# A change to a kernel

A Trainium2 kernel in Tile. Each change is traced through the code before it is run; then its result is given, and at the end why.

## The inputs

From the reference program:

~~~python
D_MODEL = 1024
BATCH = 1
SEQ = 512
DEPTH = 2
MEM_LEN = 256
GRID_W = 64
CHUNK = 128
Q_BLOCK = 128
EPS = 1e-6
GM_GROUPS = 4
GM_GROUP_DIM = 128
GM_WIDTH = GM_GROUPS * GM_GROUP_DIM
HEAD_DIM = 64
N_Q_HEADS = 8
N_KV_HEADS = 2
Q_PER_KV = N_Q_HEADS // N_KV_HEADS
ATT_WIDTH = N_Q_HEADS * HEAD_DIM
KV_WIDTH = N_KV_HEADS * HEAD_DIM
ROPE_THETA = 10000.0
MIX_WIDTH = GM_WIDTH + ATT_WIDTH
IN_WIDTH = 2 * GM_WIDTH + ATT_WIDTH + 2 * KV_WIDTH
SPLITS = (GM_WIDTH, 2 * GM_WIDTH, 2 * GM_WIDTH + ATT_WIDTH, 2 * GM_WIDTH + ATT_WIDTH + KV_WIDTH)
X_HEADS = 4
X_HEAD_DIM = D_MODEL // X_HEADS
N_EXPERTS = 16
EC_FACTOR = 2
EXPERT_FF = 1024
kernel_name = 'hybrid_gmlp_gqa_ec_encoder'
_drawn_inputs = setup_inputs
def setup_inputs(seed: int = 0) -> dict:
    key = jax.random.key(seed)
    ks = jax.random.split(key, 24)
    def nrm(k, shape, scale):
        return jax.random.normal(k, shape, jnp.float32) * scale
    def gain(k, shape):
        return 1.0 + 0.05 * jax.random.normal(k, shape, jnp.float32)
    L, D = DEPTH, D_MODEL
    return {
        'x': nrm(ks[0], (BATCH, SEQ, D), 1.0),
        'mem': nrm(ks[1], (BATCH, MEM_LEN, D), 1.0),
        'mix_norm_g': gain(ks[2], (L, D)),
        'w_in': nrm(ks[3], (L, D, IN_WIDTH), D ** -0.5),
        'gm_v_norm_g': gain(ks[4], (L, GM_WIDTH)),
        'gm_w_s': nrm(ks[5], (L, GM_GROUPS, CHUNK, CHUNK), CHUNK ** -0.5),
        'gm_b_s': gain(ks[6], (L, GM_GROUPS, CHUNK)),
        'q_norm_g': gain(ks[7], (L, HEAD_DIM)),
        'k_norm_g': gain(ks[8], (L, HEAD_DIM)),
        'branch_norm_g': gain(ks[9], (L, 2, GM_WIDTH)),
        'w_out': nrm(ks[10], (L, MIX_WIDTH, D), MIX_WIDTH ** -0.5),
        'xattn_norm_g': gain(ks[11], (L, D)),
        'mem_norm_g': gain(ks[12], (D,)),
        'xattn_w_q': nrm(ks[13], (L, D, D), D ** -0.5),
        'xattn_w_kv': nrm(ks[14], (L, D, 2 * D), D ** -0.5),
        'xattn_w_o': nrm(ks[15], (L, D, D), D ** -0.5),
        'ffn_norm_g': gain(ks[16], (L, D)),
        'w_router': nrm(ks[17], (L, D, N_EXPERTS), D ** -0.5),
        'w_gate': nrm(ks[18], (L, N_EXPERTS, D, EXPERT_FF), D ** -0.5),
        'w_up': nrm(ks[19], (L, N_EXPERTS, D, EXPERT_FF), D ** -0.5),
        'w_down': nrm(ks[20], (L, N_EXPERTS, EXPERT_FF, D), EXPERT_FF ** -0.5),
        'final_norm_g': gain(ks[21], (D,)),
    }
def setup_inputs(seed=0):
    import zlib
    import numpy as np
    out = dict(_drawn_inputs(seed))
    spreads = {}
    factors = {'xattn_norm_g': 5.971, 'mem_norm_g': 5.861, 'ffn_norm_g': 2.703}
    for name, (base, spread) in spreads.items():
        noise = np.random.default_rng([zlib.crc32(name.encode()), seed]).standard_normal(out[name].shape)
        drawn = base * np.exp(spread * noise) if base else spread * noise
        out[name] = jnp.asarray(drawn.astype(out[name].dtype))
    for name, factor in factors.items():
        out[name] = (out[name] * factor).astype(out[name].dtype)
    return out
~~~

## The kernel

This version passes the check below. Parts that the changes do not touch are left out, as marked.

~~~python
from collections import deque
import functools
import itertools
import math
from contextlib import ExitStack
import numpy as np
import concourse.bass as bass
import concourse.mybir as mybir
F32 = mybir.dt.float32
F32R = mybir.dt.float32r
I32 = mybir.dt.int32
BF16 = mybir.dt.bfloat16
# ... lines 13 to 16 left out
P = 128
D = 1024
S = 512
L = 2
M = 256
TT = S // P
KD = D // P
NE = 16
CAP = 64
# ... lines 26 to 28 left out
class Packed:
    def __init__(self):
        self.specs, self.used = [], 0
    def piece(self, ap, name, lead, k0, kw, c0, cw, experts=None, inner=False):
        ne = 1 if experts is None else len(experts)
        n = P * ne * kw * cw
        at = self.used
        self.used += n
        self.specs.append((at, name, lead, k0, kw, c0, cw, experts, inner))
        v = ap[at:at + n].rearrange("(p n) -> p n", p=P)
        if experts is None:
            return v.rearrange("p (k c) -> p k c", k=kw)
        if inner:
            return v.rearrange("p (k e c) -> p k e c", k=kw, e=ne)
        return v.rearrange("p (e k c) -> p e k c", e=ne, k=kw)
    def filled(self, g):
        out = np.empty(self.used, np.float32)
        for at, name, lead, k0, kw, c0, cw, experts, inner in self.specs:
            w = g[name][lead[0]]
            if experts is None:
                for i in lead[1:]:
                    w = w[i]
                b = w[k0 * P:(k0 + kw) * P, c0:c0 + cw].reshape(kw, P, cw).transpose(1, 0, 2)
            else:
                b = np.stack([w[e][k0 * P:(k0 + kw) * P, c0:c0 + cw].reshape(kw, P, cw) for e in experts])
# ... lines 54 to 56 left out
class InOrder:
    def __init__(self, tc):
        self.tc, self.strict, self.last = tc, False, None
    def __call__(self, ins):
        if self.strict and self.last is not None:
            self.tc.add_manual_dep(ins.ins, self.last.ins.name, mybir.DependencyInfo(
                mybir.DependencyClass.NoSync, mybir.DependencyReason.DATA), reason="in order")
        self.last = ins
        return ins
def build(tc, a, out, packed):
    nc = tc.nc
    te = InOrder(tc)
    es = ExitStack()
    ent = es.enter_context
    def pool(stack, name, bufs=1, **kw):
# ... lines 72 to 83 stand in the diff
    def bank(tag):
        return ps.tile([P, 512], F32, name=tag, tag=tag, bufs=4 if tag == "acc" else 2)
    turn = [0]
# ... lines 87 to 100 stand in the diff
        return packed.piece(a["packed"], w[0], w[1:], k0, kw, c0, cw, experts, inner)
    latest = [None]
    def split_ps(p, hi, lo, col=None):
        if col is None:
            first = nc.scalar.activation(hi, p, AF.Copy)
            nc.vector.tensor_tensor(lo, p, hi.bitcast(F32), op=ALU.subtract)
        else:
            first = nc.scalar.activation(hi, p, AF.Copy, scale=col)
            nc.vector.scalar_tensor_tensor(lo, p, col, hi.bitcast(F32), op0=ALU.mult, op1=ALU.subtract)
        latest[0] = first
        return first
# ... lines 112 to 115 left out
    def sumsq(dst, src, n):
        j = wk.tile([P, 512], BF16, name="junk", bufs=1)
        return nc.scalar.activation(j[:, 0:n], src, AF.Square, accum_out=dst)
    def rstd_from(dst, ssq, n, more=None):
        sh = list(ssq.shape)
        w = max(math.prod(sh[1:]), TT)
        if len(sh) == 2:
            v, t = (wk.tile([P, w], F32, name=nm, tag=f"{nm}{w}")[:, 0:sh[1]] for nm in ("nv", "nt"))
        else:
            v, t = (wk.tile(sh, F32, name=nm, tag=f"{nm}{w}") for nm in ("nv", "nt"))
        vec = nc.vector
        if more is None:
            vec.tensor_scalar(v, ssq, n * EPS, None, op0=ALU.add)
        else:
            vec.scalar_tensor_tensor(v, ssq, n * EPS, more, op0=ALU.add, op1=ALU.add)
# ... lines 131 to 142 left out
    def warm(n, after):
        p = bank("acc")
        for _ in range(n):
# ... lines 146 to 148 left out
    def half_sumsq(ssq, t, half, src=None):
        return sumsq(ssq[:, half, t:t + 1], (x if src is None else src)[:, t, half * 512:(half + 1) * 512], 512)
# ... lines 151 to 156 left out
    x = base.tile([P, TT, D], F32, name="x")
# ... lines 158 to 164 left out
    earlier, slots = rkc[:, 0:P], rkc[:, P:]
    wrt = base.tile([P, KD, L * NE], F32, name="wrt")
# ... lines 167 to 171 left out
    idle = pair.tile([P, P], F32, name="idle", tag="x")
# ... lines 173 to 176 left out
    for _ in range(8):
# ... lines 178 to 181 left out
    def x_transposed(hs, t, halves=(0, 1), tag=None):
        for half in halves:
            p = bank(tag) if tag else bank2()
            for kk in range(4):
                k = half * 4 + kk
                te(nc.tensor.transpose(p[:, tsl(kk)], x[:, t, tsl(k)], ident))
            p3 = p.rearrange("p (k s) -> p k s", k=4)
            last = split_ps(p3, hs[half][0][:, :, tsl(t)], hs[half][1][:, :, tsl(t)])
        return last
    aT_turn, aTp = [0], [None]
# ... lines 192 to 198 stand in the diff
        for k0 in range(0, nk, kp):
            wt = load(piece(w, r0 + k0, kp, c0, width), kp, width)
            yield from split_w(wp, wt, k0, gain)
    def split_w(wp, wt, k0, gain=None):
        kp, width = wt.shape[1], wt.shape[2]
        n = 512 // width
        for s0 in range(0, kp, n):
            hi = wp.tile([P, n, width], F32R, name="wh", tag="wh")
            lo = wp.tile([P, n, width], F32R, name="wl", tag="wl")
            for i in range(n):
                split_ps(wt[:, s0 + i], hi[:, i], lo[:, i],
                         None if gain is None else col(gain[0], gain[1], k0 + s0 + i))
            yield [(k0 + s0 + i, hi[:, i], lo[:, i]) for i in range(n)]
    def tok_group(wp, tag, aT, src, c0, width, evac, gain=None, post=None, mids=(), by=None, parts=None):
        mids = list(mids)
        banks = [bank(tag) if tag else bank2() for _ in range(TT)]
        nk = src[2]
        def mm(part, t):
            for k, wh, wl in part:
                h, lo = aT[k // 4]
                mm3(banks[t][:, 0:width], h[:, k % 4, tsl(t)], lo[:, k % 4, tsl(t)], wh, wl, k == 0, k == nk - 1)
        held = []
        for part in parts or stream(wp, src, c0, width, gain):
            if post is not None and part[-1][0] >= nk - 2 * len(part):
# ... lines 223 to 236 left out
            if mids:
                for _ in range(-(-len(mids) // ((by or nk - 2) - part[-1][0]))):
                    f = mids.pop(0)
                    if f is not None:
                        f()
        for t in range(TT):
# ... lines 243 to 251 stand in the diff
        for t in range(2):
            for half in range(2):
                half_sumsq(ssm, t, half, mem)
        rstd_from(rm, ssm[:, 0], D, ssm[:, 1])
    def mem_scaled(mem, eng):
        for t in range(2):
            eng.tensor_scalar(mem[:, t], mem[:, t], rm[:, t:t + 1], None, op0=ALU.mult)
    def mem_turned(mem, mTs, k2):
        p = bank2()
        for i in range(2):
            for t in range(2):
                te(nc.tensor.transpose(p[:, tsl(i * 2 + t)], mem[:, t, tsl(2 * k2 + i)], ident))
        for i in range(2):
            k = 2 * k2 + i
            split_ps(p[:, i * M:(i + 1) * M], mTs[0][:, k], mTs[1][:, k], col(C_MEM, 0, k))
    def kv_stream(wp, l, q):
        return stream(wp, (("xattn_w_kv", l), 0, KD), q * 512, 512)
    def k_group(wp, n, mTs, KT, parts):
        ac = [bank("acc") for _ in range(4)]
        for part in parts:
            for k, wh, wl in part:
                for c in range(4):
                    mm3(ac[c][:, 0:M], wh[:, tsl(c)], wl[:, tsl(c)], mTs[0][:, k], mTs[1][:, k], k == 0, k == KD - 1)
        for c in range(4):
            nc.scalar.copy(KT[:, n * 4 + c], ac[c][:, 0:M])
    def v_group(wp, n, mTs, V, parts):
        ac = [bank("acc") for _ in range(2)]
        for part in parts:
            for k, wh, wl in part:
                for c in range(2):
                    mm3(ac[c], mTs[0][:, k, tsl(c)], mTs[1][:, k, tsl(c)], wh, wl, k == 0, k == KD - 1)
        for c in range(2):
            nc.scalar.copy(V[:, c, n * 512:(n + 1) * 512], ac[c])
    class Final:
# ... lines 286 to 295 stand in the diff
            sumsq(self.ssq[i][:, t:t + 1], x[:, t, c0:c0 + cw], cw)
            if i == 2 and t in (0, TT - 1):
                self.scale(0 if t == 0 else 1, t + 1)
        def scale(self, t0, t1):
            if t0 == 0:
                for t in range(2):
                    nc.gpsimd.tensor_tensor(self.o[t][:, 0:768], x[:, t, 0:768], self.fg[:, 0:768], op=ALU.mult)
# ... lines 303 to 305 left out
            rstd_from(self.r[:, ts], s01, D, self.ssq[2][:, ts])
            for t in range(t0, t1):
                o, r, c = self.o[t], self.r[:, t:t + 1], 0
                if t < 2:
                    c = 768
                    nc.scalar.activation(o[:, 0:c], o[:, 0:c], AF.Copy, scale=r)
                nc.vector.scalar_tensor_tensor(o[:, c:], x[:, t, c:], r, self.fg[:, c:], op0=ALU.mult, op1=ALU.mult)
                nc.sync.dma_start(out.rearrange("(t p) d -> p t d", p=P)[:, t], o)
    for l in range(L):
# ... lines 315 to 321 stand in the diff
        s1 = ExitStack()
        at = pool(s1, f"at{l}")
        ahead = l > 0
        hT, (ssq, rx) = (hT_next, x_next) if ahead else ([aT_pair("a")], x_stats())
        hT.append(aT_pair("a"))
        kv_w = [load(piece(("w_in", l), 0, 4, 1536, 256), 4, 256)]
# ... lines 328 to 330 left out
        kv_w.append(load(piece(("w_in", l), 4, 4, 1536, 256), 4, 256))
        if l == 0:
# ... lines 333 to 336 left out
            for i in range(L):
                nc.gpsimd.tensor_tensor(wr4[:, i], wr4[:, i], cols[:, C_FFN + 8 * i:C_FFN + 8 * i + 8][:, :, None]
                                        .broadcast_to([P, KD, NE]), op=ALU.mult)
# ... lines 340 to 351 left out
        w_in = (("w_in", l), 0, KD)
# ... lines 353 to 357 left out
        def qk_in(src, dst, nh, i, t, ssq):
            r = rx[:, t:t + 1]
            s3 = src.rearrange("p (h d) -> p h d", h=nh)
# ... lines 361 to 375 left out
        def kv_evac(t, b):
            qk_in(b[:, 0:P], kd[:, t], 2, 1, t, sq[:, t, 8:10])
            nc.scalar.activation(vv[:, t], b[:, P:M], AF.Copy, scale=rx[:, t:t + 1])
        banks = [bank2() for _ in range(TT)]
        parts = [[], []]
        def kv_split(half):
            for part in split_w(wp, kv_w[half], half * 4, gmix):
                parts[half] += part
        if ahead:
            kv_split(0)
        def kv_mm(half, t):
            if not parts[half]:
                kv_split(half)
            for k, wh, wl in parts[half]:
                h, lo = hT[half]
                mm3(banks[t][:, 0:256], h[:, k % 4, tsl(t)], lo[:, k % 4, tsl(t)], wh, wl, k == 0, k == KD - 1)
# ... lines 392 to 404 left out
        rstd_from(rx, ssq[:, 0], D, ssq[:, 1])
        for t in range(TT):
            kv_evac(t, banks[t][:, 0:256])
        def pair_transposed(src, h):
            p = bank("m")
            for t in range(TT):
                te(nc.tensor.transpose(p[:, tsl(t)], src[:, t, h:h + 2].rearrange("p h d -> p (h d)"), ident))
# ... lines 412 to 419 left out
        def k_stack(i):
            if i == 0:
                kp.append(pair_transposed(kd, 0))
            p, own, other = kp[0], HALF[i], HALF[1 - i]
            kh = at.tile([P, S], F32R, name="kh", bufs=2)
            kl = at.tile([P, S], F32R, name="kl", bufs=2)
            split_ps(p[own], kh[own], kl[own])
            nc.scalar.activation(kh[other], p[own], AF.Copy)
            nc.vector.tensor_tensor(kl[other], p[own], kh[own].bitcast(F32), op=ALU.subtract)
            ks.append((kh, kl))
# ... lines 430 to 438 left out
        ath = atp.tile([P, 4, S], F32R, name="ath", tag="a2")
        atl = atp.tile([P, 4, S], F32R, name="atl", tag="a2")
        sqs = at.tile([P, S], F32, name="sqs")
        last_exp, last_turn = [None], [None]
        def q_stack(h):
            p = pair_transposed(qd, h)
            both = []
            for i in range(2):
                own, other = HALF[i], HALF[1 - i]
                qs = at.tile([P, S], F32R, name="qs", bufs=3)
                nc.scalar.activation(qs[own], p[own], AF.Copy)
                nc.vector.tensor_tensor(qs[other], p[own], qs[own].bitcast(F32), op=ALU.subtract)
                both.append(qs)
            return both
        def probs(h, qs, t):
# ... lines 454 to 461 left out
            pt = at.tile([P, S], F32, name="P", bufs=7)
# ... lines 463 to 468 left out
        def p_transposed(Ps, kt):
# ... lines 470 to 472 left out
            o = at.tile([P, S], F32, name="PT", bufs=8)
# ... lines 474 to 484 left out
        def pv_out(pv, hp):
            if hp == 0:
                nc.scalar.activation(sqs, pv, AF.Square)
            else:
                sqt = at.tile([P, S], F32, name="sqt", tag="rj", bufs=3)
                nc.scalar.activation(sqt, pv, AF.Square)
                nc.gpsimd.tensor_tensor(sqs, sqs, sqt, op=ALU.add)
            split_ps(pv, ath[:, hp], atl[:, hp], col(C_BR, l, 4 + hp))
        v_banks = [bank("acc") for _ in range(TT)]
        v_stream = stream(wp, w_in, 512, 512, gmix)
        def v_parts(n=KD):
            for (k, wh, wl), in itertools.islice(v_stream, n):
                for t in range(TT):
                    h, lo = hT[k // 4]
                    mm3(v_banks[t], h[:, k % 4, tsl(t)], lo[:, k % 4, tsl(t)], wh, wl, k == 0, k == KD - 1)
        v_parts(2)
        even, prev, qss = [], None, q_stack(0)
        for h in range(NH + 1):
            cur, PT = [], []
            for t in range(TT):
                if h < NH:
                    cur.append(probs(h, qss[h], t))
                if h % 2 == 1 and t == 1 and h + 1 < NH:
                    qss += q_stack(h + 1)
                if h > 0:
                    PT.append(p_transposed(prev, t))
# ... lines 511 to 515 left out
        v = at.tile([P, TT, S], F32, name="v")
        u = at.tile([P, TT, S], F32, name="u", tag="qd")
# ... lines 518 to 521 left out
        def gelu(dst, src, **kw):
            g = nc.scalar.activation(dst, src, AF.Gelu_apprx_tanh, **kw)
# ... lines 524 to 538 left out
        def out_proj(tag, pair, r0, n, r, **kw):
# ... lines 540 to 542 left out
            tok_group(wp, tag, [pair], (("w_out", l), r0 // P, 4), n * 512, 512, evac, **kw)
# ... lines 544 to 553 left out
        for g in range(4):
# ... lines 555 to 557 left out
            split_ps(p, gmh[:, g], gml[:, g], col(C_BR, l, g))
# ... lines 559 to 561 left out
        s1.close()
        out_proj("acc", (ath, atl), 512, 0, r_at)
        out_proj("acc", (ath, atl), 512, 1, r_at)
        if l == 0:
            mTs = [atp.tile([P, KD, M], F32R, name="mT", tag="a2") for _ in range(2)]
            mem = load(mem_src, 2, D)
            mem_stats(mem)
# ... lines 569 to 575 stand in the diff
        hT = [aT_pair("a"),
              (xb.tile([P, 4, S], F32R, name="ah1", tag="ah1"), xb.tile([P, 4, S], F32R, name="al1", tag="al1"))]
        ssq, rx = x_stats()
        def x1_done(half):
            def f(t):
                x_transposed(hT, t, (half,))
                half_sumsq(ssq, t, half)
# ... lines 583 to 585 left out
        rstd_from(rx, ssq[:, 0], D, ssq[:, 1])
# ... lines 587 to 590 left out
        if l == 0:
            for n in range(2):
                k_group(wp, n, mTs, KT, kv_stream(wp, l, n))
        qh = xb.tile([P, KD, S], F32R, name="qh")
        ql = xb.tile([P, KD, S], F32R, name="ql")
        def q_group(n):
            ac = [bank("acc") for _ in range(4)]
            for part in stream(wp, (("xattn_w_q", l), 0, KD), n * 512, 512, (C_XAT, l)):
                for k, wh, wl in part:
                    h, lo = hT[k // 4]
                    for c in range(4):
                        mm3(ac[c], wh[:, tsl(c)], wl[:, tsl(c)], h[:, k % 4], lo[:, k % 4], k == 0, k == KD - 1)
            for c in range(4):
                split_ps(ac[c], qh[:, n * 4 + c], ql[:, n * 4 + c])
        def scores(hp):
            Ps, kk = [], []
            for i in range(2):
                h = 2 * hp + i
                hi = xb.tile([P, 2, M], F32R, name="kh", bufs=2)
                lo = xb.tile([P, 2, M], F32R, name="kl", bufs=2)
                split_ps(KT[:, 2 * h:2 * h + 2], hi, lo)
                kk.append((hi, lo))
            for t in range(TT):
                s = bank("s")
                for i in range(2):
                    h = 2 * hp + i
                    for c in range(2):
                        mm3(s[:, i * M:(i + 1) * M], qh[:, 2 * h + c, tsl(t)], ql[:, 2 * h + c, tsl(t)],
# ... lines 619 to 623 left out
                pt = xb.tile([P, 2, M], F32, name="P", bufs=8)
                rs = wk.tile([P, 2], F32, name="rs2", bufs=4)
                for i in range(2):
                    nc.scalar.activation(pt[:, i], s[:, i * M:(i + 1) * M], AF.Exp, bias=nb[:, i:i + 1],
# ... lines 628 to 632 left out
                Ps.append(pt)
            return Ps
        oT = []
        def p_turned(hp, i):
            Ps = (P0, P1)[hp]
            pp = (atp.tile([P, 4, S], F32R, name="PT4", tag="a2") if l > 0 and hp == 0 else
                  xb.tile([P, 4, S], F32R, name="PT4", tag=("ah1", "al1")[i]))
            PT = []
            for mt in range(2):
# ... lines 642 to 644 left out
                ph, pl = pp[:, 2 * mt], pp[:, 2 * mt + 1]
                split_ps(p, ph, pl)
                PT.append((ph, pl))
            return PT
        def attended(hp, i, PT, banks):
            h = 2 * hp + i
            Vh = xb.tile([P, 2, M], F32R, name="Vh", tag="kh" if l == 0 else "Vh", bufs=2 if l == 0 else 1)
            Vl = xb.tile([P, 2, M], F32R, name="Vl", tag="kl" if l == 0 else "Vl", bufs=2 if l == 0 else 1)
            split_ps(V[:, :, h * M:(h + 1) * M], Vh, Vl)
            for c in range(2):
                o = banks()
                for mt in range(2):
                    mm3(o, Vh[:, mt, tsl(c)], Vl[:, mt, tsl(c)], PT[mt][0], PT[mt][1], mt == 0, mt == 1)
                split_ps(o, oT[hp][0][:, 2 * i + c], oT[hp][1][:, 2 * i + c])
        q_group(0)
        P0 = scores(0)
# ... lines 661 to 667 stand in the diff
            for n in range(2):
                v_group(wp, n, mTs, V, kv_stream(wp, l, 2 + n))
        for hp in range(2):
            oT.append(aT_pair("o"))
            for i in range(2):
                if hp == 0 or l == 0:
                    attended(hp, i, early[i] if early else p_turned(hp, i), lambda: bank("acc"))
# ... lines 675 to 681 left out
        def first_o(mids=()):
            wo1 = load(piece(w_o[0], 4, 4, 0, 512), 4, 512)
            tok_group(wp, "acc", oT, w_o, 0, 512, o_evac(0), mids=mids, by=4,
                      parts=itertools.chain(split_w(wp, wo0, 0), split_w(wp, wo1, 4)))
        if l > 0:
            turned = {}
            mids = []
            for i in range(2):
                mids.append(lambda i=i: turned.update({i: p_turned(1, i)}))
                mids.append(lambda i=i: attended(1, i, turned[i], bank2))
            first_o(mids)
        s3.close()
        s2.close()
# ... lines 695 to 701 stand in the diff
        plg, pl = bank("s"), bank("s")
        pl = pl[:, 0:2 * TT * NE].rearrange("p (h t e) -> p h t e", h=2, t=TT)
        lgA = wk.tile([P, TT, NE], F32, name="lgA", bufs=1)
        xt2 = pool(dense, f"x2t{l}", 2)
        x2t = {}
        def x2_transposed(t, half):
# ... lines 708 to 710 left out
            for q in range(nq):
# ... lines 712 to 714 left out
                c0 = half * 512 + q * w * P
                if nq == 2:
                    dst = wk.tile([P, 1], F32, name="m", bufs=4) if q == 0 else ssq[:, 1, t:t + 1]
                    j = wk.tile([P, 512], BF16, name="junk", bufs=1)[:, 0:w * P]
                    xq = x[:, t, c0:c0 + w * P]
# ... lines 720 to 738 left out
        def x2_summed(t, half):
            pe[0] = te(nc.tensor.matmul(pl[:, half, t], lgp[t] if half else lgp[0][:, t], sel[:, l], start=True, stop=True))
        def half0_summed():
            for t in range(TT):
                x2_summed(t, 0)
            nc.scalar.copy(lgA, pl[:, 0])
# ... lines 745 to 751 left out
        def split_first(i):
            hi, lo = (xk.tile([P, 2, M], F32R, name=nm, tag=nm) for nm in ("xkh", "xkl"))
            nc.scalar.activation(hi, x[:, 2 * i:2 * i + 2, 0:M], AF.Copy)
            nc.gpsimd.tensor_tensor(lo, x[:, 2 * i:2 * i + 2, 0:M], hi.bitcast(F32), op=ALU.subtract)
            xk0.append((hi, lo))
# ... lines 757 to 760 left out
        rows_d = rows_p.tile([S, W], F32, name=f"rows{l}")
        for t in range(TT):
            nc.scalar.dma_start(rows_d[tsl(t), 0:D], x[:, t])
# ... lines 764 to 766 left out
        dense.close()
        wps.close()
        mo = ExitStack()
        ex1 = pool(mo, f"ex{l}")
# ... lines 771 to 776 left out
        last = rstd_from(rx, ssq[:, 0], D, ssq[:, 1])
        nosync(nc.vector.tensor_tensor(lg, pl[:, 1], lgA, op=ALU.add), last, "ready later")
# ... lines 779 to 787 left out
        def rank_rows(pr):
            ab = [mp.tile([P, S], F32, name="ab", tag=f"hs{e}") for e in range(2)]
            n = 2 if pr == 0 else 1
            for e in range(2):
                for h in range(n):
                    p, w = bank2(), TT // n
                    for t in range(h * w, (h + 1) * w):
                        pe[0] = te(nc.tensor.transpose(p[:, tsl(t - h * w)],
                                                    aff[:, t, 2 * pr + e:2 * pr + e + 1].broadcast_to([P, P]), ident))
# ... lines 797 to 800 left out
        def rank_first():
            warm(WARM[0], pe[0])
            rs_ = [bank2() for _ in range(2)]
# ... lines 804 to 810 left out
            scratch = ex1.tile([P, 8 * S], BF16, name="cmp", tag="e")
            oG = mp.tile([P, TT, P], F32R, name="oG", tag="oS", bufs=2)
            def one_hot(e):
                es = slice(e * CAP, (e + 1) * CAP)
                return nc.vector.tensor_tensor(oG[:, :, es], number[:, None, :].broadcast_to([P, TT, CAP]),
# ... lines 816 to 818 left out
            for e in range(2):
                behind = []
                for j in range(TT):
                    i = (e * TT + j) % 6 * (S + P)
                    c = scratch[:, i:i + S + P]
# ... lines 824 to 826 left out
                    if w < S:
                        nc.gpsimd.tensor_scalar(c[:, w:S], ab[e][:, w:S], own, None, op0=ALU.is_le)
                    nc.vector.scalar_tensor_tensor(c[:, S:], ab[e][:, tsl(j)], own, earlier,
# ... lines 830 to 836 left out
                    counted(e, c, j, slice(S, S + P), j == TT - 1)
# ... lines 838 to 841 left out
        def slots_turned(pr, oG):
            oSs[pr] = mp.tile([P, S], F32R, name="oS", bufs=2)
# ... lines 844 to 846 left out
            nc.scalar.copy(oSs[pr], p)
        def rank_compare(pr, e, ab):
            res = []
            for j in range(TT):
                if j % 2 == 0:
                    two = xk.tile([P, 2, S], BF16, name="cmp", tag=("xkh", "xkl")[j // 2])
                c = two[:, j % 2]
                own = aff[:, j, 2 * pr + e:2 * pr + e + 1]
# ... lines 855 to 861 left out
                res.append(c)
            return res
        def rank_count(pr, cs):
            p = bank2()
            for j in range(TT):
                for e in range(2):
                    te(nc.tensor.matmul(p[e * 64:(e + 1) * 64], ones_b, cs[e][j], start=j == 0, stop=j == TT - 1))
# ... lines 869 to 892 stand in the diff
        gx = mp.tile([P, 8], F32, name="gx")
        ey, lp = ExitStack(), [None]
        eyp = pool(ey, f"ey{l}")
        def late():
            if lp[0] is None:
                ey.close()
                lp[0] = pool(mo, f"late{l}")
            return lp[0]
        def scalars(pr, own, aff_at):
            nc.gpsimd.tensor_copy(rsl[:, pr:pr + 1], own[:, aff_at[2]:aff_at[2] + 1])
            for e in range(2):
                sl = slice(e * 64, (e + 1) * 64)
                nc.gpsimd.tensor_copy(gx[sl, pr:pr + 1], own[sl, aff_at[e]:aff_at[e] + 1])
        def gather_first(oG, last):
            split = {}
            def split_tokens(c):
                f = slice(c * M, (c + 1) * M)
                split[c] = []
                for i in range(2):
                    if c == 1:
                        xkh = mp.tile([P, 2, M], F32R, name="xkh", tag=f"hT{i}")
                        xkl = mp.tile([P, 2, M], F32R, name="xkl", tag=f"hs{i}")
                    else:
                        w = M + 4 if c == 3 else M
                        xkh, xkl = (xk.tile([P, 2, w], F32R, name=nm, tag=nm) for nm in ("xkh", "xkl"))
                    src = x[:, 2 * i:2 * i + 2, f]
                    hi = nc.scalar.activation(xkh[:, :, 0:M], src, AF.Copy)
                    eng = nc.vector if c == 1 else nc.gpsimd
                    lo = eng.tensor_tensor(xkl[:, :, 0:M], src, xkh[:, :, 0:M].bitcast(F32), op=ALU.subtract)
                    if c == 3:
                        for k, own in ((M, 0), (M + 2, NE)):
# ... lines 924 to 927 left out
                    if c == 1:
                        nosync(lo, last, "not waited for yet")
                    elif c == 2:
                        nosync(hi, last_xg[0], "not waited for yet")
                    split[c].append((xkh, xkl))
# ... lines 933 to 935 left out
            xT = mp.tile([P, KD, P], F32, name="xT", tag="xT")
            def gathered(c, between=None):
                if c not in split:
                    split_tokens(c)
                p, w = bank2(), M + 4 if c == 3 else M
                for t in range(TT):
# ... lines 942 to 944 left out
                    if between is not None and t == 2:
                        between()
                xg = (wk.tile([P, M], F32, name="xg", tag="junk", bufs=1) if c != 1 else
                      mp.tile([P, M], F32, name="xg", tag="hs1"))
                last_xg[0] = nc.scalar.copy(xg, p[:, 0:M])
                if c == 3:
                    nc.vector.tensor_copy(rsl[:, 0:1], p[:, M + 2:M + 3])
                    for e in range(2):
                        sl = slice(e * 64, (e + 1) * 64)
                        nc.vector.tensor_copy(gx[sl, 0:1], p[sl, M + e:M + e + 1])
                return xg
            def step(c, more=None):
                xg = gathered(c)
                if more is None:
                    return turned(xT, 2 * c, xg)
                turned(xT, 2 * more, gathered(more, lambda: turned(xT, 2 * c, xg)))
            return xT, step
        def turned(xT, k, xg):
            p, n = bank2(), xg.shape[1] // P
# ... lines 964 to 968 left out
        def gather(pr):
            xg = late().tile([P, W], F32, name="xr")
            nc.gpsimd.iota(xg[:, 0:S], [[1, S]], base=0, channel_multiplier=0, allow_small_or_imprecise_dtypes=True)
            at = wk.tile([P, 1], F32, name="m", bufs=4)
            nc.vector.scalar_tensor_tensor(xg[:, S:2 * S], oSs[pr].bitcast(F32), 1.0, xg[:, 0:S], op0=ALU.mult,
                                           op1=ALU.mult, accum_out=at)
            idx = mp.tile([P, 1], I32, name="idx")
            nc.vector.tensor_copy(idx, at)
            nc.gpsimd.indirect_dma_start(xg, None, rows_d, bass.IndirectOffsetOnAxis(ap=idx, axis=0))
            scalars(pr, xg, (D + 2 * pr, D + 2 * pr + 1, D + NE))
            return xg
# ... lines 980 to 1028 stand in the diff
            rs1 = rsl[:, pr:pr + 1]
            q = pr + 1
            todo = [[] for _ in range(8)]
            rr, cc, xg, xT_next = [], {}, [], []
            def later(i, f, *args):
                todo[i].append(functools.partial(f, *args))
            def next_turned(half):
                if not half:
                    xT_next.append(mp.tile([P, KD, P], F32, name="xT", tag="xT"))
                turned(xT_next[0], 4 * half, xg[0][:, 512 * half:512 * half + 512])
            todo[0] += carry
            carry.clear()
            if q < NE // 2:
                todo[0].insert(min(1, len(todo[0])), lambda: rr.extend(rank_rows(q)))
                d = 1 if pr == 0 else 0
# ... lines 1044 to 1046 left out
                later(3 + d, lambda: xg.append(gather(q)))
                for half in range(2):
                    later(5 + d + half, next_turned, half)
            def between(i):
                for f in todo[i] + plan.get((pr, i), []):
# ... lines 1052 to 1064 left out
            def scatter(c0, cw, y):
                yhl = late().tile([P, 2, 512], F32R, name="yhl")
                yh, yl = yhl[:, 0, 0:cw], yhl[:, 1, 0:cw]
                split_ps(y, yh, yl, gx[:, pr:pr + 1])
                def add():
                    for t in range(TT):
                        o = bank2()[:, 0:cw]
                        te(nc.tensor.matmul(o, oSs[pr][:, tsl(t)], yh, start=True, stop=False))
                        te(nc.tensor.matmul(o, oSs[pr][:, tsl(t)], yl, start=False, stop=True))
                        xs_ = x[:, t, c0:c0 + cw]
                        nc.vector.tensor_tensor(xs_, o, xs_, op=ALU.add)
                        if final is not None:
                            final.added(c0, cw, t)
                    if c0 + cw == D:
                        oSs.pop(pr)
                return add
            def weights(part, acc, lhs):
                for k, ws in part:
                    for e in range(2):
                        te(nc.tensor.matmul(acc[e * 64:(e + 1) * 64], lhs(k)[:, e * 64:(e + 1) * 64], ws[e],
                                  start=k == 0, stop=k == KD - 1))
            hss = []
            for n in range(2):
                acc = [bank("acc") for _ in range(2)]
                for k0 in (0, 4):
                    if pr == 0:
                        loads = [(gi, k1, first_load(src, k1, n * 512))
# ... lines 1092 to 1099 stand in the diff
                            if k0 + i == 0:
                                step(0, 1)
                            elif k0 + i < 6:
                                step(k0 // 4 + 2)
                        weights(part, acc[gi], lambda k: xT[:, k])
                    if n == 1 and k0 == 0:
                        hidden_transposed(0, hss[0])
                    between(2 * n + k0 // 4)
                    if pr == 0 and n == 0 and k0 == 4:
                        slots_turned(0, oG)
                hss.append(hidden(n, *acc))
            te.strict = True
            last = q == NE // 2
            if last:
                twos = tuple((k0, 2) for k0 in range(0, KD, 2))
                parts = [(0, 512, twos), (512, 256, twos), (768, 256, ((0, 4), *twos[2:]))]
            else:
                parts = [(c0, 512, ((0, 4), (4, 4))) for c0 in (0, 512)]
            final = Final() if last and l + 1 == L else None
            add = None
            for n, (c0, cw, chunks) in enumerate(parts):
                y = bank("acc")[:, 0:cw]
                for k0, kw in chunks:
# ... lines 1123 to 1130 stand in the diff
                        hidden_transposed(1, hss[1])
                    if n > 0 and k0 + kw == 4:
                        add()
                    if last and l + 1 < L and n == 1 and k0 == 4:
                        for t in range(TT):
                            x_transposed(hT_next, t, (0,))
                            half_sumsq(x_next[0], t, 0)
                    if not last:
                        between(4 + 2 * n + k0 // 4)
                if final is not None and n + 1 == len(parts):
                    final.load_gain()
                add = scatter(c0, cw, y)
            if last:
                add()
            else:
                carry.append(add)
# ... lines 1147 to 1164 stand in the diff
    f = np.float32
    g = {k: np.asarray(v) for k, v in inp.items()}
    arr = {}
    arr["x"] = np.ascontiguousarray(g["x"].reshape(S, D))
    arr["mem"] = np.ascontiguousarray(g["mem"].reshape(M, D))
    def cols(v):
        return v.reshape(-1, P).T
# ... lines 1172 to 1179 left out
    arr["rows"] = np.ascontiguousarray(np.broadcast_to(row, (P,) + row.shape))
    arr["fg"] = np.ascontiguousarray(np.broadcast_to(g["final_norm_g"], (P, D)))
    arr["wsT"] = np.ascontiguousarray(g["gm_w_s"].transpose(3, 0, 1, 2).reshape(P, L * 4, P))
    arr["wrt"] = np.ascontiguousarray(g["w_router"].reshape(L, KD, P, NE).transpose(2, 1, 0, 3).reshape(P, KD, L * NE))
    arr["sel"] = np.ascontiguousarray(np.tile(np.eye(32, dtype=f), (4, 1)).reshape(P, L, NE))
    t = np.arange(S)
    fr = np.exp((-math.log(10000.0) * np.arange(16, dtype=f) / f(16)).astype(f)).astype(f)
# ... lines 1187 to 1189 left out
    s2 = np.stack([-s, s], axis=-1).reshape(S, 64)
# ... lines 1191 to 1195 left out
def kernel(**inputs):
# ... lines 1197 to 1201 left out
    a = {k: nc.dram_tensor("i_" + k, v.shape, mybir.dt.from_np(v.dtype), kind="ExternalInput").ap()
# ... lines 1203 to 1205 left out
    a["packed"] = nc.dram_tensor("i_packed", (total,), F32, kind="ExternalInput").ap()
    packed = Packed()
    out = nc.dram_tensor("o_x", (S, D), F32, kind="ExternalOutput").ap()
# ... lines 1209 to 1213 left out
    return r.results[0]["o_x"].reshape(1, S, D)
~~~

## The check

Each version is built for the chip and then run in the instruction-level simulator with its race detector on. The run must end, and the outputs must be finite and agree with the reference within bounds. A version can fail by a data race, a semaphore race, a deadlock, NaN or inf, wrong values, a read of memory that it has not written, or a refusal by the build. The simulator fills memory that was never written with NaN and refuses most reads of bytes that still belong to an earlier tile. Tile gives a tile its slot at its first write; tiles of one tag take their slots in the order in which the code first writes them, while other ready work may be reordered; a deadlock over slots is found when the kernel is built.

## Change 1, to the kernel above

~~~diff
--- before.py
+++ after.py
@@ -72,12 +72,13 @@
         return stack.enter_context(tc.tile_pool(name=name, bufs=bufs, reuse_waits="tile", **kw))
     base = pool(es, "base")
     wk = pool(es, "wk", 2)
-    pair = pool(es, "pair", 2)
-    RD, RM = 3, 14
-    kvp = pool(es, "kvp", 2, side="right")
-    KV_FROM = 2
-    ring, more = [None], [None, None]
+    pair = pool(es, "pair")
+    RD, RM = 3, 7
+    kvp = pool(es, "kvp", side="right")
+    KV_STEP = 22
+    ring, ex_ = [None], [None]
     order = deque()
+    halves = []
     ps = ent(tc.tile_pool(name="ps", bufs=4, space=PSUM))
     rows_p = ent(tc.tile_pool(name="rows", bufs=1, space=bass.MemoryType.DRAM))
     W = D + NE + 2
@@ -87,14 +88,28 @@
     def bank2():
         turn[0] ^= 1
         return bank("ms"[turn[0]])
-    def slot(shape, dt, nm, hold=False):
-        kind = order.popleft() if order else "w"
-        if order and not hold and kind != "y":
+    def double(shape, dt, nm, hold=False):
+        if hold:
+            kind = "w"
+            order.remove(kind)
+        else:
+            kind = order.popleft()
             order.append(kind)
-        pl, tag = {"w": (ring[0], "w"), "k": (kvp, "k"), "e": (more[0], "e"), "y": (more[1], "y"), "x": (pair, "x")}[kind]
+        pl, tag = {"w": (ring[0], "w"), "k": (kvp, "k"), "x": (pair, "x")}[kind]
         return pl.tile(shape, dt, name=nm, tag=tag)
+    def room(*dims):
+        if not order:
+            return ring[0].tile([P, *dims], F32, name="w", tag="w")
+        if not halves:
+            t = double([P, 2, 2048], F32, "w")
+            halves.extend((t[:, 0], t[:, 1]))
+        return shaped(halves.pop(0), dims)
+    def shaped(v, dims):
+        v = v[:, 0:math.prod(dims)]
+        names = "abc"[:len(dims)]
+        return v.rearrange(f"p ({' '.join(names)}) -> p {' '.join(names)}", **dict(zip(names, dims)))
     def load(src, b, c):
-        t = slot([P, b, c], F32, "w")
+        t = room(b, c)
         nc.sync.dma_start(t, src)
         return t
     def piece(w, k0, kw, c0, cw, experts=None, inner=False):
@@ -192,7 +207,8 @@
     def aT_pair(nm):
         aT_turn[0] ^= 1
         pl, tag = (pair, "x") if aT_turn[0] else (aTp[0], "aT")
-        return tuple(pl.tile([P, 4, S], F32R, name=nm + i, tag=tag) for i in "hl")
+        t = pl.tile([P, 2, 4, S], F32R, name=nm, tag=tag)
+        return t[:, 0], t[:, 1]
     def stream(wp, src, c0, width, gain=None):
         kp = 2048 // width
         w, r0, nk = src
@@ -243,9 +259,10 @@
             evac(t, banks[t][:, 0:width])
     mem_src = a["mem"].rearrange("(t p) d -> p t d", p=P)
     def kv_tiles():
-        while "k" in order:
+        if "k" in order:
             order.remove("k")
-        return kvp.tile([P, KD, M], F32, name="KT", tag="k"), kvp.tile([P, 2, D], F32, name="V", tag="k")
+        t = kvp.tile([P, 2, 2048], F32, name="KV", tag="k")
+        return shaped(t[:, 0], (KD, M)), shaped(t[:, 1], (2, D)), shaped(t[:, 0], (4, 512))
     rm = base.tile([P, 2], F32, name="rm")
     def mem_stats(mem):
         ssm = wk.tile([P, 2, 2], F32, name="ssm")
@@ -286,10 +303,10 @@
         def __init__(self):
             (a01, self.r), (b01, _) = x_stats(), x_stats()
             self.ssq = [a01[:, 0], a01[:, 1], b01[:, 0], b01[:, 1]]
-            o = [slot([P, 2, D], F32, "o") for _ in range(2)]
-            self.o = [o[t // 2][:, t % 2] for t in range(TT)]
+            o = double([P, TT, D], F32, "o")
+            self.o = [o[:, t] for t in range(TT)]
         def load_gain(self):
-            self.fg = slot([P, D], F32, "fg")
+            self.fg = room(D)
             nc.sync.dma_start(self.fg, a["fg"])
         def added(self, c0, cw, t):
             i = (0, 512, 768).index(c0)
@@ -315,7 +332,7 @@
         dense = ExitStack()
         wps = ExitStack()
         wp = pool(wps, f"wp{l}", 3)
-        aTp[0] = pool(dense, f"aT{l}", 2)
+        aTp[0] = pool(dense, f"aT{l}")
         s2 = ExitStack()
         ring[0] = pool(s2, f"ringd{l}", RD, side="right")
         atp = pool(s2, f"atp{l}", 2)
@@ -569,7 +586,7 @@
             mem_scaled(mem, nc.vector)
             for k2 in range(KD // 2):
                 mem_turned(mem, mTs, k2)
-            KT, V = kv_tiles()
+            KT, V, wo0 = kv_tiles()
         out_proj("acc", (gmh, gml), 0, 0, r_gm)
         s3 = ExitStack()
         xb = pool(s3, f"xb{l}")
@@ -661,7 +678,6 @@
         early = [p_turned(0, i) for i in range(2)] if l > 0 else []
         q_group(1)
         P1 = scores(1)
-        wo0 = kvp.tile([P, 4, 512], F32, name="w", tag="k")
         w_o = (("xattn_w_o", l), 0, KD)
         nc.sync.dma_start(wo0, piece(w_o[0], 0, 4, 0, 512))
         if l == 0:
@@ -695,7 +711,7 @@
         rst = ExitStack()
         xk = pool(rst, f"xk{l}", 2, side="right")
         ring[0] = pool(rst, f"ringm{l}", RM, side="right")
-        order.extend(["w"] * 7 + ["k"] + ["w"] * (RM - 8) + ["k", "w"])
+        order.extend(["w"] * RM + ["k"])
         if l == 0:
             first_o()
         ssq, rx = x_stats()
@@ -869,24 +885,33 @@
             oSs[pr] = mp.tile([P, S], F32R, name="oS", bufs=2)
             nc.vector.tensor_scalar(oSs[pr], p, slots, None, op0=ALU.is_equal)
         wg_, wu_, wd_ = ("w_gate", l), ("w_up", l), ("w_down", l)
-        def wload(src, e, k0, c0, cw=512, kw=4):
-            return load(piece((*src, e), k0, kw, c0, cw), kw, cw)
+        def wload(src, ee, k0, c0):
+            t = double([P, 2, 4, 512], F32, "w")
+            nc.sync.dma_start(t, piece(src, k0, 4, c0, 512, ee))
+            return [t[:, i] for i in range(2)]
+        ahead2 = {}
+        again = []
         def first_load(src, k0, c0):
-            t = slot([P, 2, 2, 512], F32, "w")
+            if k0 == 6 and c0 > 0:
+                if src is wu_:
+                    for k1 in (0, 4):
+                        ahead2[k1] = wload(wd_, (0, 1), k1, 0)
+                t = ex_[0].tile([P, 2, 2, 512], F32, name="w", tag="e") if src is wu_ else \
+                    eyp.tile([P, 2, 2, 512], F32, name="w", tag="y")
+            else:
+                t = room(2, 2, 512)
             nc.sync.dma_start(t, piece(src, k0, 2, c0, 512, (0, 1), True))
             if k0 == c0 == 0:
                 again.append(t)
             return t
-        def second_load(src, k0, c0):
+        def second_load():
             order.rotate(-1)
-            t = again.pop(0)
-            for i in range(2):
-                k1 = k0 + 2 * i
-                nc.sync.dma_start(t[:, i], piece(src, k1, 2, c0, 512))
-            return t.rearrange("p i k c -> p (i k) c")
-        again = []
+            for e in range(2):
+                for i in range(2):
+                    nc.sync.dma_start(again[e][:, i], piece((*wd_, e), 2 * i, 2, 512, 512))
+            return [t.rearrange("p i k c -> p (i k) c") for t in again]
         def both_load(src, ee, k0, c0, cw, kw):
-            t = slot([P, 2, kw, cw], F32, "w")
+            t = room(2, kw, cw)
             nc.sync.dma_start(t, piece(src, k0, kw, c0, cw, ee))
             return [t[:, i] for i in range(2)]
         rsl = mp.tile([P, 8], F32, name="rsl")
@@ -980,49 +1005,53 @@
         oG, last = rank_first()
         xT, step = gather_first(oG, last)
         nc.scalar.dma_start(rows_d.rearrange("(t p) w -> p t w", p=P)[:, :, D:], aff)
-        more[:] = ex1, eyp
-        order.extend("xxe")
-        order.insert(14, "y")
+        ex_[0] = ex1
+        order.append("x")
+        halves.clear()
         plan = {}
         def planned(step, f, *args):
             plan.setdefault(divmod(step, 8), []).append(functools.partial(f, *args))
         if l + 1 < L:
             kv = {}
+            def kv_room(src, *dims):
+                t = ex1.tile([P, *dims], F32, name="w", tag="e")
+                nc.gpsimd.dma_start(t, src)
+                return t
             def kv_start():
                 kv["out"] = kv_tiles()
-                kv["mT"] = [slot([P, KD, M], F32R, "mT", True) for _ in range(2)]
-                kv["hi"], kv["lo"] = (slot([P, KD, M], F32R, "wkv", True) for _ in range(2))
-                kv["mem"] = load(mem_src, 2, D)
+                for nm in ("mT", "wkv"):
+                    t = double([P, 2, KD, M], F32R, nm, True)
+                    kv[nm] = t[:, 0], t[:, 1]
+                kv["mem"] = kv_room(mem_src, 2, D)
             def kv_load(u):
-                kv["w"] = load(piece(("xattn_w_kv", l + 1), 0, KD, u * M, M), KD, M)
+                kv["w"] = kv_room(piece(("xattn_w_kv", l + 1), 0, KD, u * M, M), KD, M)
             def kv_split(k0):
                 for k in range(k0, k0 + 4, 2):
-                    split_ps(kv["w"][:, k:k + 2], kv["hi"][:, k:k + 2], kv["lo"][:, k:k + 2])
+                    split_ps(kv["w"][:, k:k + 2], kv["wkv"][0][:, k:k + 2], kv["wkv"][1][:, k:k + 2])
             def kv_products(u):
                 mh, ml = kv["mT"]
                 ac = [bank("acc") for _ in range(2)]
                 for k in range(KD):
-                    wh, wl = kv["hi"][:, k], kv["lo"][:, k]
+                    wh, wl = kv["wkv"][0][:, k], kv["wkv"][1][:, k]
                     for c in range(2):
                         if u < 4:
                             mm3(ac[c][:, 0:M], wh[:, tsl(c)], wl[:, tsl(c)], mh[:, k], ml[:, k], k == 0, k == KD - 1)
                         else:
                             mm3(ac[c][:, 0:M], mh[:, k, tsl(c)], ml[:, k, tsl(c)], wh, wl, k == 0, k == KD - 1)
                 if u == 7:
-                    order.extend("w" * 4)
+                    order.extend("ww")
                 for c in range(2):
                     dst = kv["out"][0][:, 2 * u + c] if u < 4 else kv["out"][1][:, c, (u - 4) * M:(u - 3) * M]
                     nc.scalar.copy(dst, ac[c][:, 0:M])
-            step0 = 8 * KV_FROM
-            planned(step0, kv_start)
-            planned(step0 + 1, lambda: mem_scaled(kv["mem"], nc.gpsimd))
+            planned(KV_STEP, kv_start)
+            planned(KV_STEP + 1, lambda: mem_scaled(kv["mem"], nc.gpsimd))
             for k2 in range(KD // 2):
-                planned(step0 + 2 + k2, lambda k2: mem_turned(kv["mem"], kv["mT"], k2), k2)
+                planned(KV_STEP + 2 + k2, lambda k2: mem_turned(kv["mem"], kv["mT"], k2), k2)
             for u in range(8):
-                planned(step0 + 4 + 4 * u, kv_load, u)
-                planned(step0 + 5 + 4 * u, kv_split, 0)
-                planned(step0 + 6 + 4 * u, kv_split, 4)
-                planned(step0 + 7 + 4 * u, kv_products, u)
+                planned(KV_STEP + 6 + 4 * u, kv_load, u)
+                planned(KV_STEP + 7 + 4 * u, kv_split, 0)
+                planned(KV_STEP + 8 + 4 * u, kv_split, 4)
+                planned(KV_STEP + 9 + 4 * u, kv_products, u)
         carry = []
         def experts(pr, xT, hT_next, x_next):
             ee = (2 * pr, 2 * pr + 1)
@@ -1092,8 +1121,8 @@
                                  for k1 in (k0, k0 + 2) for gi, src in enumerate((wg_, wu_))]
                         parts = [(gi, [(k1 + i, [w[:, i, e] for e in range(2)]) for i in range(2)]) for gi, k1, w in loads]
                     else:
-                        pairs = [[wload(src, e, k0, n * 512) for src in (wg_, wu_)] for e in ee]
-                        parts = [(gi, [(k0 + i, [pairs[e][gi][:, i] for e in range(2)]) for i in range(4)])
+                        both = [wload(src, ee, k0, n * 512) for src in (wg_, wu_)]
+                        parts = [(gi, [(k0 + i, [both[gi][e][:, i] for e in range(2)]) for i in range(4)])
                                  for gi in range(2)]
                     for i, (gi, part) in enumerate(parts):
                         if pr == 0 and n == 0 and i % 2 == 0:
@@ -1123,8 +1152,8 @@
                     if last:
                         wd = both_load(wd_, ee, k0, c0, cw, kw)
                     else:
-                        wd = [second_load((*wd_, ee[e]), k0, c0) if pr == 0 and n == 1 and k0 == 0 else
-                              wload(wd_, ee[e], k0, c0, cw, kw) for e in range(2)]
+                        wd = (ahead2[k0] if pr == 0 and n == 0 else second_load() if pr == 0 and k0 == 0 else
+                              wload(wd_, ee, k0, c0))
                     weights([(k, [wd[e][:, k - k0] for e in range(2)]) for k in range(k0, k0 + kw)], y,
                             lambda k: hTs[k // 4][:, k % 4])
                     if n == 0 and k0 + kw == 4:
@@ -1147,18 +1176,18 @@
             return xT_next[0] if xT_next else None
         for pr in range(NE // 2):
             if pr + 1 == NE // 2 and l + 1 < L:
-                while "x" in order:
-                    order.remove("x")
+                order.remove("x")
                 hT_next, x_next = [aT_pair("a")], x_stats()
             else:
                 hT_next = x_next = None
             xT = experts(pr, xT, hT_next, x_next)
         te.strict = False
         order.clear()
+        halves.clear()
         mo.close()
         rst.close()
         if l + 1 < L:
-            KT, V = kv["out"]
+            KT, V, wo0 = kv["out"]
     es.close()
 _BIG = ("w_in", "w_out", "xattn_w_q", "xattn_w_kv", "xattn_w_o", "w_gate", "w_up", "w_down")
 def host_arrays(inp):
~~~

### Trace

1. The hunks in order.
 - Pools: `pair` and `kvp` go to one buffer, `RM` 14 to 7, `KV_STEP = 22`, new `halves`.
 - `slot` becomes `double` (16 KiB), `room` (half a double) and `shaped`; `load` uses `room`.
 - `aT_pair` makes one tile `[P,2,4,S]` and returns two views; `aT` gets one buffer.
 - `kv_tiles` makes one KV tile and adds a view `wo0` over KT's half.
 - `Final` takes one double for `o` and a room for `fg`.
 - `wo0` loses its own tile; `order` becomes seven `w` and one `k`.
 - Expert loads: `wload` brings both experts in one double; `first_load` uses rooms, `y` and `e`; `ahead2`; `second_load` refills `again`.
 - The next layer's KV work loads through `ex1` tag `e` on the gpsimd queue, later steps.
 - `order.remove("x")`, `halves.clear()`, `wo0` from `kv["out"]`.

2. Space. A piece was 2048 fp32, 8 KiB a partition. Ring: 14×8 = 112 KiB before, 7×16 = 112 KiB now. `pair`, `kvp` and `aT`: 2×8 against 1×16. `[P,2,4,S]` is 4096 words = 16 KiB. `RD` stays 3 with 8 KiB tiles, since `order` is empty in the dense part and `room` then makes a single `[P,*dims]` tile. Tag `e` holds `scratch`, 8·512 bf16 = 8 KiB, and now 8 KiB loads. There is no growth.

3. `aT_pair`. Does one buffer per pair break a lifetime? Each old pair filled both slots of its tag, so a new pair already needed both old halves freed. `idle` shares tag `x` and now blocks `hT[0]`'s hi half too, where before it blocked only the lo half; the split writes the two together, so `idle` had to be finished there already. Views `h[:, k % 4, tsl(t)]` index `[P,4,S]` unchanged.

4. `wo0` aliases KT. Could the DMA overwrite KT before its last read? KT is read in `scores(0)` and `scores(1)` by `split_ps(KT[:, 2 * h:2 * h + 2], ...)`; `nc.sync.dma_start(wo0, ...)` stands after `P1 = scores(1)`. Both are views of one tile, so the write-after-read is a tracked dependency. `V` is the other half, and `v_group` writes only that. `(4,512)` is 2048 words, exactly the half. In layer 1 `KT, V, wo0 = kv["out"]` binds all three before use.

5. Room count before the experts. Layer 0: `first_o` loads `wo1`, then the second output half streams two pieces (kp = 4, KD = 8), three rooms: D1 full, D2 half. Part of that code is left out. `halves.clear()` drops any odd half, so the experts start on a fresh double either way. Order is then `w5,k,w,w,x`; layer 1, with two rooms, has `w6,k,w,x`. Both have nine entries.

6. Pair 0, `first_load`. n=0: k1 = 0,2,4,6 for gate and up, 8 rooms, 4 doubles. n=1: k1 = 0,2,4, 6 rooms, 3 doubles. At k1=6 gate takes `y`; up first calls `wload` for `ahead2[0]` and `ahead2[4]`, two doubles, then takes `e`. Total 9 doubles, one full trip of `order`, 14 rooms, `halves` empty. In layer 1 the seven are w×6 and k, then w and x. The w after the wrap needs D1's slot, whose readers (output projection) stand earlier. The x needs the pair tile of `oT[0]`, also consumed earlier. `y` and `e` are read in the up product; `late()` closes `ey` first at step 4, after it.

7. `second_load`. `again` holds gate k=0 and up k=0, both halves of the first double. Order has gone exactly round, so its front is that double; `order.rotate(-1)` skips it. `again[e][:, i]` is `[P,2,512]`, matching `piece((*wd_, e), 2 * i, 2, 512, 512)`; k = 0..3, columns 512..1023. The rearrange gives `[P,4,512]`, read as `wd[e][:, k - k0]`. The refill waits on the old matmuls through the tile's history. If the next `w` has to await this double, its readers are still earlier in the code, so no cycle arises.

8. A middle pair: `wload(src, ee, k0, n * 512)` fills `[P,2,4,512]`; `piece` with experts gives `p e k c`, the same shape. `both[gi][e][:, i]` is expert e, row block k0+i. Each load's matmuls follow at once, so every slot awaited has its readers earlier.

9. Next layer's KV. Step 22 is (2,6), reached by `between(4 + 2 * n + k0 // 4)` with n=1, k0=0. `kv_tiles` removes k; two holds remove the first `w` each, leaving w5 and x. `mT` is first written at step 24, `wkv` at 29; do these strand a slot? The loads circulate over five names in seven slots, and at each first write all earlier loads have their matmuls above, so a slot frees. The KV tile is first written at step 31; the earlier k load is consumed long before.

10. Tag `e` then: mem written at 22, scaled at 23, turned at 24..27; weight u=0 loaded at 28, split at 29 and 30, multiplied at 31. The next load at 32 waits for the splits. Last, u=7: 56, 57, 58, 59, that is (7,3). Is it reached in the last pair? `between(2 * n + k0 // 4)` runs there for steps 0 to 3; yes. Only then `order.extend("ww")`, after the products that read `mT` and `wkv`. The gpsimd DMA has fp32 at both ends, so no cast, and SBUF is its target. PSUM: products run at step 3 or 7 modulo 8, with two or one `acc` banks live plus two, at most four.

11. Last pair, layer 0: `order.remove("x")` finds one x, and `hT_next` takes the pair tile. With the elided `gmh` pair taken to come from `aT_pair`, the alternation lands on `pair` as it did. Down loads: 4 + 4 + 3 = 11 rooms; the odd half is cleared at the end.

12. Last pair, layer 1: `Final` pops one of nine names for `o`, then 11 rooms plus `fg` are 6 doubles. 1 + 6 = 7, so no name comes round to `o`. `fg` is the second half of the sixth double, loaded before the `added` that calls `scale`. `o` is `[P,4,1024]` = 16 KiB, and `o[:, t]` is written in full before its store. Every byte that is read has a writer.

13. Weighing: names, shapes, columns and slot trips agree, and no wait points forward. The riskiest new access is the refill of `again` in `second_load`; `order.rotate(-1)` with exactly nine doubles and the tracked write-after-read close it. Next is `wo0` over KT, closed by its place after `scores(1)`. The remaining doubt is in left-out lines that might use the old names. The forecast is a pass.

Verdict before the run: it passes the check (chance of passing: 80 in 100).

### Result

The version passed the check. It also gave the right result on a Trainium2 chip.

## Why change 1 passed

A near version deadlocked:

~~~text
DeadlockException: Deadlock detected!
Tile w_10287 (needed by I-10288, InstDMACopy from kernel.py::903) is waiting for a slot of tag 'k' of pool 'kvp' (bufs=1); all of that tag's slots are held by KV_4845.
If the tiles on a line above must be live at the same time, raise bufs= for their tag or give some of them another tag.
  line 1237, in kernel: with tile.TileContext(nc) as tc:
~~~

From that version to this one:

~~~diff
--- before.py
+++ after.py
@@ -1184,4 +1184,5 @@
         te.strict = False
         order.clear()
+        halves.clear()
         mo.close()
         rst.close()
~~~

The weakest place is the odd half that layer 0 leaves behind. Its last pair makes 4 + 4 + 3 = 11 `room` calls from an empty `halves`, because the earlier pairs use 14 rooms or whole doubles. That is five full doubles and half of a sixth, whose other view stays in the list. Then `rst.close()` ends the ring pool that held it.

In layer 1's dense part `order` is empty, so `room` returns through `if not order` and the leftover lies untouched. Once `order.extend(["w"] * RM + ["k"])` has run, the next `room` would pop it and put a layer 1 load into a tile of the closed layer 0 ring. The added `halves.clear()` prevents that; the earlier `halves.clear()`, after `order.append("x")`, comes too late.

The near version differs only by this line, and the build found a deadlock. The message shows `w_10287` waiting for tag `k`, held by `KV_4845`. Likely the late write kept the old tile alive, so layer 1 tiles over its bytes could not start. On that reading the layer 1 dense work that reads KV stalled, so `KV_4845` was never released and tag `k` was not freed for the expert load. The message does not name the stale tile. The deciding rule, that a view in `halves` must not outlive its ring, comes from the code, supported by the near run.

The trace in hindsight. The forecast was right. Step 11 decided it: it counted 4 + 4 + 3 = 11 rooms and noted that "the odd half is cleared at the end", which is exactly the line the near version lacks. It did not follow what an uncleared half would do in layer 1, and step 13 called the refill of `again` the riskiest access instead.

One step is false in a detail. Step 6 says that `y` and `e` are read in the up product, but `eyp.tile(...)` is taken when `src` is not `wu_`, so `y` holds gate weights and is read in the gate product; only `e` is read in the up product. Both products stand before step 4, so its conclusion about `late()` holds.

Step 5 rested on left-out lines for the rooms of the second output half, and step 11 on the left-out `gmh` pair. The pass settles that neither these nor the left-out uses of old names break the build or the values, and the chip run agrees.

To carry over. When a change hands out parts of a tile from a Python list that outlives the pool, count what remains in the list as the pool closes and find the first later call that could pop it, an early return that skips the list included.
